# A change to a kernel

A Trainium2 kernel in raw Bass. Each change is traced through the code before it is run; then its result is given, and at the end why.

## The inputs

From the reference program:

~~~python
D_MODEL = 2048
BATCH = 1
SEQ = 256
DEPTH = 2
HEAD_DIM = 64
BLOCK = 128
GROUP_WIDTH = D_MODEL // 4
MIX_WIDTH = 4 * GROUP_WIDTH
ROPE_THETA = 10000.0
NEG_INF = -1e30
LN_EPS = 1e-5
RMS_EPS = 1e-5
A_HEADS = GROUP_WIDTH // HEAD_DIM
A_KV_HEADS = 2
SWA_WINDOW = 128
B_HEADS = GROUP_WIDTH // (2 * HEAD_DIM)
B_VDIM = 2 * HEAD_DIM
C_HEADS = GROUP_WIDTH // HEAD_DIM
DILATION_PAIRS = ((128, 1), (512, 4), (2048, 16))
D_HEADS = GROUP_WIDTH // HEAD_DIM
IDX_HEADS = 8
IDX_DIM = 64
DSA_TOPK_MAX = 256
PEER_HEADS = 8
PEER_TOPK = 16
N_KEYS = 128
N_EXPERTS = N_KEYS * N_KEYS
PEER_QDIM = 256
PEER_HALF = PEER_QDIM // 2
PEER_BLOCK = 128
ALPHA = (2 * DEPTH) ** 0.25
BETA = (8 * DEPTH) ** -0.25
VALUE_SLOTS = (2, 5, 8, 11)
IN_WIDTH = sum(IN_SPLITS)
kernel_name = 'hybrid_headgroup_swa_diff_dilated_dsa_peer_deepnorm'
_drawn_inputs = setup_inputs
def setup_inputs(seed: int = 0) -> dict:
    key = jax.random.key(seed)
    ks = jax.random.split(key, 14)
    f = jnp.float32
    offsets = np.concatenate([[0], np.cumsum(IN_SPLITS)])
    col_scale = np.ones((IN_WIDTH,), np.float32)
    for slot in VALUE_SLOTS:
        col_scale[offsets[slot]:offsets[slot + 1]] = BETA
    x = jax.random.normal(ks[0], (BATCH, SEQ, D_MODEL), f)
    w_in = jax.random.normal(ks[1], (DEPTH, D_MODEL, IN_WIDTH), f) * (D_MODEL ** -0.5) * jnp.asarray(col_scale)
    attn_sinks = 0.5 * jax.random.normal(ks[2], (DEPTH, A_HEADS), f)
    diff_lambda = 0.1 * jax.random.normal(ks[3], (DEPTH, 4, HEAD_DIM), f)
    diff_norm_g = 1.0 + 0.02 * jax.random.normal(ks[4], (DEPTH, B_VDIM), f)
    w_out = jax.random.normal(ks[5], (DEPTH, MIX_WIDTH, D_MODEL), f) * (MIX_WIDTH ** -0.5) * BETA
    ln1_g = 1.0 + 0.02 * jax.random.normal(ks[6], (DEPTH, D_MODEL), f)
    ln1_b = 0.02 * jax.random.normal(ks[7], (DEPTH, D_MODEL), f)
    peer_wq = jax.random.normal(ks[8], (DEPTH, D_MODEL, PEER_HEADS * PEER_QDIM), f) * (D_MODEL ** -0.5)
    peer_keys = jax.random.normal(ks[9], (DEPTH, PEER_HEADS, 2, N_KEYS, PEER_HALF), f) * (PEER_HALF ** -0.5)
    peer_u = jax.random.normal(ks[10], (DEPTH, N_EXPERTS, D_MODEL), f) * (D_MODEL ** -0.5)
    peer_v = jax.random.normal(ks[11], (DEPTH, N_EXPERTS, D_MODEL), f) * BETA * (PEER_HEADS ** -0.5)
    ln2_g = 1.0 + 0.02 * jax.random.normal(ks[12], (DEPTH, D_MODEL), f)
    ln2_b = 0.02 * jax.random.normal(ks[13], (DEPTH, D_MODEL), f)
    return {'x': x, 'w_in': w_in, 'attn_sinks': attn_sinks, 'diff_lambda': diff_lambda,
            'diff_norm_g': diff_norm_g, 'w_out': w_out, 'ln1_g': ln1_g, 'ln1_b': ln1_b,
            'peer_wq': peer_wq, 'peer_keys': peer_keys, 'peer_u': peer_u, 'peer_v': peer_v,
            'ln2_g': ln2_g, 'ln2_b': ln2_b}
def setup_inputs(seed=0):
    import zlib
    import numpy as np
    out = dict(_drawn_inputs(seed))
    spreads = {}
    factors = {'attn_sinks': 8.0, 'diff_lambda': 5.29, 'diff_norm_g': 7.636}
    for name, (base, spread) in spreads.items():
        noise = np.random.default_rng([zlib.crc32(name.encode()), seed]).standard_normal(out[name].shape)
        drawn = base * np.exp(spread * noise) if base else spread * noise
        out[name] = __import__('jax').numpy.asarray(drawn.astype(out[name].dtype))
    for name, factor in factors.items():
        out[name] = (out[name] * factor).astype(out[name].dtype)
    return out
~~~

## The kernel

This version passes the check below. Parts that the changes do not touch are left out, as marked.

~~~python
from contextlib import ExitStack
import math
import numpy as np
import concourse.bass as bass
from concourse import mybir
F32 = mybir.dt.float32
F32R = mybir.dt.float32r
U32 = mybir.dt.uint32
ALU = mybir.AluOpType
ACT = mybir.ActivationFunctionType
AX = mybir.AxisListType.X
P = 128
DEPTH, D, L = 2, 2048, 256
NB = L // P
DC = D // P
W = 512
HD = 64
HALF = HD // 2
TILE = 2048
HT = TILE // 2
NRAW, NSPLIT = 4, 4
BODY = 2 * NRAW
# ... lines 23 to 28 left out
PH, PK, NKEY = 8, 16, 128
# ... lines 30 to 67 left out
    items, at = score_items()
# ... lines 69 to 98 left out
def build(nc, x_in, w_in, w_out, wq, keys, u_t, v_t, ln, sinks, lamp, subg, layer_consts,
          rope, masks, eye, iota, ln_cols, out):
    ITEMS, ITEM_AT = score_items()
# ... lines 102 to 109 left out
    a_dram = nc.dram_tensor("gates_scratch", [NKEY, P, P], F32, kind="Internal").ap()
    g_dram = nc.dram_tensor("gelu_scratch", [NKEY, P, L], F32, kind="Internal").ap()
    with ExitStack() as ctx:
        def sb(name, shape, dt=F32):
            return ctx.enter_context(nc.sbuf_tensor(name, shape, dt))
        x = sb("x", [P, NB, D])
        xhl = sb("xhl", [P, DC, 2, L], F32R)
        xh, xl = xhl[:, :, 0, :], xhl[:, :, 1, :]
        raw = [sb(f"raw{i}", [P, TILE]) for i in range(NRAW)]
# ... lines 119 to 124 stand in the diff
        par = sb("par", [P, 8 + 128 + 4])
        st = sb("st", [P, 3, NB * N_HEAD_ITEMS])
        small = sb("small", [P, 96])
        key_cols = [small[:, 64 + i * 4:68 + i * 4] for i in range(2)]
        stats = sb("stats", [P, NB, 4, 6])
        norm = sb("norm", [P, NB, 5])
        cols_1, cols_2 = sb("cols_1", [P, 2, DC]), sb("cols_2", [P, 2, DC])
        sel = sb("sel", [P, 3, NB, NSEL])
        sel_t = sb("sel_t", [P, 3, L])
        gelu_out = [sb(f"gelu_out{i}", [P, L]) for i in range(2)]
        key_now = sb("key_now", [P, 2, NKEY])
        cand = sb("cand", [P, PK * PK])
# ... lines 137 to 154 left out
        qk_t, at = region(0, 32, L)
        vals, at = region(at, NB, V_END)
        ln2_gb, _ = region(16 * L, 2, D)
        mixed_t, at = region(at, 8, L)
        mixed_b, at = region(at, NB, W)
        bias_causal, at = region(at, L)
        bias_swa, at = region(at, L)
        bias_dil, at = region(at, L)
        trig, at = region(at, 2 * NB, 2, HD)
        assert at <= 16384
        ln_gb, at = region(0, 2, D)
        q_t, at = region(at, 2 * PH, L)
        keys_sb, at = region(at, 2 * PH, NKEY)
        assert at <= 16384
        gates = arena[:, :].rearrange("p (i t) -> p i t", t=P)
        pm = [scr[:, i * HEAD_COLS:(i + 1) * HEAD_COLS] for i in range(4)]
        ra = [scr[:, 2304 + b * W:2304 + (b + 1) * W] for b in range(NB)]
        rb = scr[:, 3328:3328 + W]
        turn_f = [scr[:, i * 2 * L:(i + 1) * 2 * L] for i in range(3)]
        probs_t_b = [arena[:, 1024 + h * HEAD_COLS:1024 + (h + 1) * HEAD_COLS] for h in range(4)]
        sel_flat = sel.rearrange("p a b n -> p (a b n)")
        probs_t = [at[:, i * HEAD_COLS:(i + 1) * HEAD_COLS] for at in (scr[:, 1536:2304], sel_flat) for i in range(2)]
# ... lines 177 to 180 left out
        sel_t_flat = sel_t.rearrange("p a t -> p (a t)")
        iscore = [sel_t_flat[:, c] for c in block_cols]
        bias_dsa = [sel_t_flat[:, HEAD_COLS:2 * HEAD_COLS][:, c] for c in block_cols]
        lamp_b = cand[:, 0:4 * HD]
        key_s = [scr[:, b * 2048:(b + 1) * 2048].rearrange("p (a n) -> p a n", n=NKEY) for b in range(NB)]
        TG = 4
# ... lines 187 to 205 stand in the diff
        first_in = [ctx.enter_context(nc.semaphore(f"first_in{i}")) for i in range(NRAW)]
        def turn_bank(r, k):
            if r == 1:
                return bank[13 - k] if k >= 6 else bank[4 + k % 2]
            return bank[4 + k % 4]
        def own_value(kind):
# ... lines 212 to 215 left out
        def sem(name):
            shared.append(ctx.enter_context(nc.semaphore(name)))
            return shared[-1]
        rope_parts, roped, v_stored = sem("rope_parts"), sem("roped"), sem("v_stored")
        staged, staged_read = sem("staged"), sem("staged_read")
        irelu, iacc = sem("irelu"), sem("iacc")
        summed_up, weighted = sem("summed_up"), sem("weighted")
        scored, masked_done = sem("scored"), sem("masked_done")
        exp_done, sink_exp, mixed_probs = sem("exp_done"), sem("sink_exp"), sem("mixed_probs")
        pv_done, head_out = sem("pv_done"), sem("head_out")
        rms_sum, rms_root, rms_scaled = sem("rms_sum"), sem("rms_root"), sem("rms_scaled")
        lam_sum, lam_exp = sem("lam_sum"), sem("lam_exp")
        cleared = ctx.enter_context(nc.semaphore("cleared"))
        prev = None
        with nc.Block() as block:
            for layer in range(DEPTH):
                def sem(name):
                    return ctx.enter_context(nc.semaphore(f"{name}_{layer}"))
                raw_in = [sem(f"raw_in{i}") for i in range(NRAW)]
                hi_done, lo_done, half_used = sem("hi_done"), sem("lo_done"), sem("half_used")
                par_in, mask_in = sem("par_in"), sem("mask_in")
                turned, turn_hi, turn_lo = sem("turned"), sem("turn_hi"), sem("turn_lo")
                out_evac = sem("out_evac")
                ln_in, ln_var, ln_root, ln_factors = sem("ln_in"), sem("ln_var"), sem("ln_root"), sem("ln_factors")
                normed_act, normed_dve = sem("normed_act"), sem("normed_dve")
                turn_full, b0_done = sem("turn_full"), sem("b0_done")
                cols_in = sem("cols_in")
                keys_in, q_stored = sem("keys_in"), sem("q_stored")
                keyed, keys_stored = sem("keyed"), sem("keys_stored")
                key_copied, key_read = sem("key_copied"), sem("key_read")
                gate_arg, gate_exp, routed = sem("gate_arg"), sem("gate_exp"), sem("routed")
# ... lines 247 to 252 stand in the diff
                gelu_stored = [sem(f"gelu_stored{i}") for i in range(2)]
                gelu_got = [sem(f"gelu_got{i}") for i in range(4)]
                gate_got = [sem(f"gate_got{i}") for i in range(4)]
                prod_done, ah_done, al_done = sem("prod_done"), sem("ah_done"), sem("al_done")
                y_done = sem("y_done")
                dve_step = sem("dve_step")
                def of_layer(t):
                    s = t[bass.ds(layer, 1)]
# ... lines 261 to 265 left out
                def _(sp):
                    if layer == 0:
# ... lines 268 to 274 left out
                        sp.dma_start(iota_k[:], iota.partition_broadcast(P)).then_inc(iota_in, 16)
# ... lines 276 to 288 left out
                    sp.dma_start(sinks_b, sinks[bass.ds(layer, 1)].partition_broadcast(P)).then_inc(par_in, 16)
                    sp.dma_start(lamp_b, lamp[bass.ds(layer, 1)].partition_broadcast(P)).then_inc(par_in, 16)
                    sp.dma_start(subg_b, subg[bass.ds(layer, 1)].partition_broadcast(P)).then_inc(par_in, 16)
                    sp.dma_start(trig.rearrange("p a b c -> p (a b c)"), rope).then_inc(par_in, 16)
                    sp.dma_start(cols_1[:], ln_cols[bass.ds(layer, 1), 0].rearrange("a p c n -> (a p) c n")).then_inc(cols_in, 16)
# ... lines 294 to 298 left out
                    sp.dma_start(lay_b, layer_consts[bass.ds(layer, 1)].partition_broadcast(P)).then_inc(par_in, 16)
# ... lines 300 to 309 left out
                    sp.wait_ge(gate_evac, STEPS)
                    with sp.Fori(0, PIECES // NRAW) as i:
                        for j in range(NRAW):
                            load(tiles(u_t), AT_U, i + (2 * quarter + 1), j)
                            row = i * (NRAW * ROWS) + j * ROWS
                            sp.dma_start(a_dram[bass.ds(row, ROWS)].rearrange("i p t -> p i t"),
                                         gates[:, bass.ds(row, ROWS), :]).then_inc(gates_out, 16)
# ... lines 317 to 320 left out
                    def side(m, j, first=False):
                        if not first:
                            sp.wait_ge(prod_done, m - 3)
                        sp.dma_start(gelu_in[j], g_dram[bass.ds(m, 1)].rearrange("a p t -> (a p) t")).then_inc(gelu_got[j], 16)
                        sp.dma_start(gate_in[j], a_dram[bass.ds(m, 1)].rearrange("a p t -> (a p) t")).then_inc(gate_got[j], 16)
# ... lines 326 to 343 left out
                    sp.dma_start(cols_2[:], ln_cols[bass.ds(layer, 1), 1].rearrange("a p c n -> (a p) c n")).then_inc(cols_in, 16)
# ... lines 345 to 350 left out
                def _(pe):
# ... lines 352 to 372 left out
                    def turned_for(r, src, kc):
                        for k in {0: (0, 1, 2, 3), 1: (4, 5), 2: (6, 7)}.get(kc, ()):
                            turn_step(r, src, k)
                        pe.wait_ge(turn_lo, r * (DC // 2) + kc + 1)
# ... lines 377 to 403 left out
                    def scores(pair):
# ... lines 405 to 410 left out
                        for b in range(NB):
                            for n in pair:
                                qp, kp, half = score_operands(*ITEMS[n])
# ... lines 414 to 475 left out
                    for t in range(N_SLOTS):
# ... lines 477 to 490 left out
                        else:
                            pe.wait_ge(turn_lo, DC // 2 + t - AT_OUT + 1)
# ... lines 493 to 506 left out
                    for g in range(D // W):
                        if g >= 2:
                            pe.wait_ge(q_summed, 4 * (g - 1))
                        for kc in range(HPG):
# ... lines 511 to 513 left out
                            for j in range(4):
                                q_bank = bank[4 * (g % 2) + j]
                                at = [slice(c4 * W + j * P, c4 * W + (j + 1) * P) for c4 in range(KC)]
                                last = both_parts(q_bank, [hi[kc % NSPLIT][:, i] for i in at], [lo[kc % NSPLIT][:, i] for i in at],
# ... lines 518 to 520 left out
                    for b in range(NB):
                        for k in range(4):
                            pe.wait_ge(q_summed, max(12, 4 * k + 4) if b == 0 else 16)
                            for j in range(4):
                                last = pe.matmul(bank[4 * b + k][:, j * P:(j + 1) * P], q_t[:, 4 * k + j, b * P:(b + 1) * P],
                                                 keys_sb[:, 4 * k + j, :], start=True, stop=True)
                            last.then_inc(keyed, 1)
                    def hidden(i, j, first=False):
                        pe.wait_ge(lo_done, i * BODY + (AT_U + j + 1))
                        if j % 2 == 0 and not first:
                            pe.wait_ge(summed, i * NRAW + (j // 2 - 1))
                        h = bank[j // 2 % 2]
                        at = [slice(c8 * P, (c8 + 1) * P) for c8 in range(DC // 2)]
                        last = both_parts(h, [hi[j % NSPLIT][:, i] for i in at], [lo[j % NSPLIT][:, i] for i in at],
                                          range(j % 2 * (DC // 2), (j % 2 + 1) * (DC // 2)))
# ... lines 536 to 548 stand in the diff
                            for j in range(BODY):
                                hidden(0, j, first=j < 4)
                        with pe.Fori(2 * b * quarter + (b == 0), (2 * b + 1) * quarter) as i:
                            for j in range(BODY):
                                hidden(i, j)
                        for j in range(BODY):
                            hidden((2 * b + 1) * quarter, j)
                            if j == 4:
                                pe.wait_ge(routed, b + 1)
                                for k in range(3):
                                    last = pe.transpose(bank[2][:, k * P:(k + 1) * P], sel[:, k, b, :], ident[:])
# ... lines 560 to 573 stand in the diff
                            y = bank[4 * b + 2 * (j % 2) + q][:]
                            vh, vl = hi[j % NSPLIT][:, q * W:(q + 1) * W], lo[j % NSPLIT][:, q * W:(q + 1) * W]
                            pe.matmul(y, a_h, vh, start=start, stop=False)
                            pe.matmul(y, a_h, vl, start=False, stop=False)
                            last = pe.matmul(y, a_l, vh, start=False, stop=stop)
                        return last
                    def gather(i, j, start=False):
                        m, half = j // 2, j % 2
                        pe.wait_ge(lo_done, i * BODY + (AT_V + j + 1))
                        if half == 0:
# ... lines 584 to 590 left out
                    with pe.Fori(1, N_V // BODY - 1) as i:
# ... lines 592 to 607 left out
                def _(act):
                    def split_hi(at, i, j, first=False):
# ... lines 610 to 615 left out
                        if not first:
                            act.wait_ge(half_used, i * BODY + (at + j + 1 - NSPLIT))
                        half = raw[j // 2][:, (j % 2) * HT:(j % 2 + 1) * HT]
                        act.activation(hi[j % NSPLIT][:], half, ACT.Copy).then_inc(hi_done, 1)
                    def turn_high(r, k):
                        if r == 1 and k < 4:
                            act.wait_ge(head_out, 2 * k + 2)
                            act.wait_ge(half_used, AT_IN + N_IN - HPG + k + 1)
                            act.activation(xh[:, 2 * k:2 * k + 2, :], mixed_t[:, 2 * k:2 * k + 2, :], ACT.Copy).then_inc(turn_hi, 1)
# ... lines 625 to 627 left out
                        else:
                            act.wait_ge(turned, {0: k + 1, 1: DC // 2 + k - 3, 2: DC // 2 + 2 + k + 1}[r])
                        if r == 1:
                            act.activation(xh[:, 2 * k:2 * k + 2, :], turn_bank(r, k)[:].rearrange("p (a b) -> p a b", a=2),
                                           ACT.Copy).then_inc(turn_hi, 1)
                            return
                        cols = cols_1 if r else cols_2
                        if k % 2 == 0:
                            if k >= 2:
                                act.wait_ge(turn_lo, r * (DC // 2) + k - 1)
# ... lines 638 to 642 left out
                            act.wait_ge(turn_full, (DC // 4) * (r // 2) + k // 2 + 1)
                            act.activation(xh[:, 2 * k:2 * k + 2, :], turn_f[0][:].rearrange("p (a b) -> p a b", a=2),
                                           ACT.Copy).then_inc(turn_hi, 1)
# ... lines 646 to 650 left out
                    def store_rope(r, b):
                        act.wait_ge(staged, TURN_NO["rope", r, b] + 1)
                        act.activation(qk_t[:, 4 * r:4 * r + 4, b * P:(b + 1) * P],
                                       bank[6][:].rearrange("p (a b) -> p a b", a=4), ACT.Copy).then_inc(staged_read, 1)
                    def store_probs(kind, h):
# ... lines 656 to 665 left out
                        act.activation(dst, bank[6][:, 0:HEAD_COLS], ACT.Copy).then_inc(staged_read, 1)
                    def store_v(g, at):
                        act.wait_ge(half_used, AT_IN + HPG * (g + 1))
                        for b in range(NB):
                            act.activation(vals[:, b, at:at + W], bank[2 * (g % 2) + b][:], ACT.Copy).then_inc(v_stored, 1)
                    def store_q_group(g):
                        act.wait_ge(half_used, AT_WQ + HPG * (g + 1))
                        for j in range(4):
                            act.activation(q_t[:, 4 * g + j, :], bank[4 * (g % 2) + j][:, L:2 * L], ACT.Copy).then_inc(q_stored, 1)
# ... lines 675 to 677 left out
                    def normalize(k, b, qs):
                        act.wait_ge(ln_factors, k * NB + b + 1)
                        for q in qs:
                            cols = x[:, b, q * W:(q + 1) * W]
                            act.activation(cols, cols, ACT.Identity, bias=norm[:, b, 4:5], scale=norm[:, b, 3:4]).then_inc(normed_act, 1)
# ... lines 683 to 702 left out
                    def relu(n):
# ... lines 704 to 706 left out
                        act.activation(pm[n % 4], bank[4 + n % 2][:, 0:HEAD_COLS], ACT.Relu).then_inc(irelu, 1)
                    def exps(n):
                        kind, h, part = ITEMS[n]
                        for b in range(NB):
                            i = NB * head_item(n) + b
                            cols = pm[n % 4][:, block_cols[b]]
# ... lines 713 to 718 left out
                    def weigh(n):
# ... lines 720 to 723 left out
                        for b in range(NB):
                            i = NB * head_item(n) + b
                            cols = pm[n % 4][:, block_cols[b]]
                            act.activation(cols, cols, ACT.Identity, scale=st[:, 2, i:i + 1]).then_inc(weighted, 1)
# ... lines 728 to 781 left out
                    for m in range(6, N_WQ):
                        split_hi(AT_WQ, m // BODY, m % BODY)
                        if m >= BODY and m % BODY == NSPLIT - 1:
                            store_q_group(m // BODY - 1)
                    for j in range(NSPLIT - 1):
                        split_hi(AT_U, 0, j)
                    store_q_group(3)
                    split_hi(AT_U, 0, NSPLIT - 1)
                    for k in range(8):
                        act.wait_ge(keyed, k + 1)
                        act.activation(key_s[k // 4][:, 4 * (k % 4):4 * (k % 4) + 4, :],
                                       bank[k][:].rearrange("p (a n) -> p a n", a=4), ACT.Copy).then_inc(keys_stored, 1)
                    def take_cross(i, m, rounds, first=False):
                        act.wait_ge(half_used, i * BODY + (AT_U + 2 * m + 2))
                        if not first:
                            act.wait_ge(gelu_stored[m % 2], rounds * 16)
                        act.activation(gelu_out[m % 2][:], bank[m % 2][:, L:2 * L], ACT.Copy).then_inc(crossed, 1)
                    def gelu(i, m):
                        act.wait_ge(summed, i * NRAW + (m + 1))
                        act.activation(gelu_out[m % 2][:], gelu_out[m % 2][:], ACT.Gelu).then_inc(gelu_done, 1)
                        act.wait_ge(gelu_done, i * NRAW + (m + 1))
# ... lines 803 to 815 stand in the diff
                        ahead = j + NSPLIT
                        if not last or ahead < BODY:
                            split_hi(AT_U, i + ahead // BODY, ahead % BODY)
                        else:
                            split_hi(AT_V, 0, ahead % BODY)
                        if j % 2 == 0 and not (first and j == 0):
                            gelu(i, j // 2 - 1)
                        if last and j == BODY - 1:
                            gelu(i, j // 2)
                    for b in range(NB):
                        if b == 0:
                            for j in range(BODY):
                                half_body(0, j, first=True)
                        with act.Fori(2 * b * quarter + (b == 0), (2 * b + 1) * quarter) as i:
                            for j in range(BODY):
                                half_body(i, j)
                        for j in range(BODY):
                            half_body((2 * b + 1) * quarter, j)
                            if j == 1:
                                act.wait_ge(gate_arg, b + 1)
                                act.activation(sel[:, 2, b, :], sel[:, 2, b, :], ACT.Exp).then_inc(gate_exp, 1)
                            if j == 4:
                                act.wait_ge(sel_turned, b + 1)
                                act.activation(sel_t[:, :, b * P:(b + 1) * P], bank[2][:, 0:3 * P].rearrange("p (s t) -> p s t", s=3),
# ... lines 840 to 854 stand in the diff
                    for j in range(BODY):
                        half_body(4 * quarter - 1, j, last=True)
                        if j == BODY - 2:
                            a_high(0, 0)
                    def second_body(i, j, last=False):
# ... lines 860 to 862 left out
                        ahead = j + NSPLIT
# ... lines 864 to 866 left out
                    with act.Fori(0, N_V // BODY - 1) as i:
# ... lines 868 to 872 left out
                def _(pool):
# ... lines 874 to 879 left out
                    for r in range(N_ROPED):
                        for b in range(NB):
                            pool.wait_ge(rope_parts, NB * r + b + 1)
                            if r != G_MIX:
                                pool.tensor_tensor(ra[b], ra[b], rb, ALU.add).then_inc(roped, 1)
                            else:
                                dup = ra[b].rearrange("p (h r e) -> p h r e", r=2, e=HD)
                                cos_part = rb[:, 0:4 * HD].rearrange("p (h e) -> p h e", e=HD)
                                sin_part = rb[:, 4 * HD:8 * HD].rearrange("p (h e) -> p h e", e=HD)
                                pool.tensor_tensor(dup[:, :, 0, :], cos_part, sin_part, ALU.add)
# ... lines 890 to 896 stand in the diff
                            last = pool.tensor_scalar(oh1[p][:, t, :], iota_k[:], key_cols[p][:, t:t + 1], None, ALU.is_equal)
                        last.then_inc(oh1_done, 1)
                        pool.sem_clear(cols_done)
                    pool.wait_ge(keys_stored, 8)
                    for b in range(NB):
                        def copy_keys(h):
                            pool.tensor_copy(key_now[:], key_s[b][:, bass.ds(h * 2, 2), :]).then_inc(key_copied, 1)
# ... lines 904 to 906 left out
                        with pool.Fori(1, PH) as h:
# ... lines 908 to 911 left out
                        first_keys(b * STEPS, 0, first=(b == 0))
                        first_keys(b * STEPS + 1, 1, first=(b == 0))
                        with pool.Fori(1, STEPS // 2) as i:
                            first_keys(i * 2 + b * STEPS, 0)
                            first_keys(i * 2 + (b * STEPS + 1), 1)
# ... lines 917 to 920 left out
                def _(dve):
                    step = [0]
                    def mark(ins):
                        step[0] += 1
                        ins.then_inc(dve_step, 1)
                        return step[0]
                    def own(n):
                        dve.wait_ge(dve_step, n)
                    def split_lo(at, i, j):
                        dve.wait_ge(hi_done, i * BODY + (at + j + 1))
                        half = raw[j // 2][:, (j % 2) * HT:(j % 2 + 1) * HT]
                        dve.tensor_tensor(lo[j % NSPLIT][:], half, hi[j % NSPLIT][:].bitcast(F32), ALU.subtract).then_inc(lo_done, 1)
                    def turn_low(r, k):
                        dve.wait_ge(turn_hi, r * (DC // 2) + k + 1)
# ... lines 935 to 940 left out
                        elif r != 1:
                            cols = cols_1 if r else cols_2
# ... lines 943 to 948 left out
                        dve.tensor_tensor(xl[:, two, :], full[:].rearrange("p (a b) -> p a b", a=2), xh[:, two, :].bitcast(F32),
                                          ALU.subtract).then_inc(turn_lo, 1)
                    def rotate(r, b):
# ... lines 952 to 969 left out
                        dve.tensor_tensor(s[:, :, HALF:HD], src[:, :, 0:HALF], sin[:, :, HALF:HD], ALU.mult).then_inc(rope_parts, 1)
                    def onto_residual(b, q, src):
                        cols = x[:, b, q * W:(q + 1) * W]
# ... lines 973 to 979 left out
                    def factors(k, b):
                        dve.wait_ge(ln_root, k * NB + b + 1)
                        own(mark(dve.reciprocal(norm[:, b, 3:4], norm[:, b, 2:3])))
                        dve.scalar_tensor_tensor(out=norm[:, b, 4:5], in0=norm[:, b, 0:1], scalar=-1.0, in1=norm[:, b, 3:4],
                                                 op0=ALU.mult, op1=ALU.mult).then_inc(ln_factors, 1)
                    def normalize(b, qs):
                        for q in qs:
                            cols = x[:, b, q * W:(q + 1) * W]
# ... lines 988 to 1012 left out
                    def affine(n, rows):
                        if n < NB * D // W:
                            q, b = n // NB, n % NB
                            cols = x[:, b, q * W:(q + 1) * W]
                            ahead = mark(dve.tensor_tensor(cols, cols, rows[:, 0, q * W:(q + 1) * W], ALU.mult))
                        if n:
                            q, b = (n - 1) // NB, (n - 1) % NB
                            cols = x[:, b, q * W:(q + 1) * W]
# ... lines 1021 to 1045 left out
                    def indexer_add(h):
                        dve.wait_ge(irelu, h + 1)
                        for b in range(NB):
# ... lines 1049 to 1052 left out
                            dve.scalar_tensor_tensor(out=iscore[b], in0=pm[h % 4][:, block_cols[b]], scalar=iw[:, h:h + 1],
                                                     in1=iscore[b] if h else bias_causal[:, L - K:L], op0=ALU.mult,
                                                     op1=ALU.add if h else ALU.subtract).then_inc(iacc, 1)
# ... lines 1056 to 1082 left out
                    def row_max(n):
# ... lines 1084 to 1086 left out
                        for b in range(NB):
# ... lines 1088 to 1091 left out
                            dve.tensor_tensor_reduce(out=pm[n % 4][:, block_cols[b]], in0=bank[4 + n % 2][:, block_cols[b]], in1=bias,
                                                     scale=1.0, scalar=small[:, 32 + h:33 + h] if kind == "A" else -TAKEN,
                                                     op0=ALU.add, op1=ALU.min, accum_out=st[:, 0, i:i + 1]).then_inc(masked_done, 1)
                    def row_sums(n):
# ... lines 1096 to 1106 left out
                        first = i - NB
                        own(mark(dve.reciprocal(st[:, 2, first:i + NB], st[:, 1, first:i + NB])))
                        plus, minus = pm[(n - 1) % 4], pm[n % 4]
                        for b in range(NB):
                            cols = minus[:, block_cols[b]]
                            scaled_minus = mark(dve.tensor_scalar(cols, cols, st[:, 2, i + b:i + b + 1], neg_lam, ALU.mult, ALU.mult))
                        own(scaled_minus)
                        for b in range(NB):
                            cols = plus[:, block_cols[b]]
                            dve.scalar_tensor_tensor(out=cols, in0=cols, scalar=st[:, 2, first + b:first + b + 1],
                                                     in1=minus[:, block_cols[b]], op0=ALU.mult, op1=ALU.add).then_inc(mixed_probs, 1)
                    def take_out(kind, h):
# ... lines 1119 to 1125 left out
                        dve.tensor_copy(mixed_t[:, h + (4 if kind == "D" else 0), :], bank[7][:, 0:L]).then_inc(head_out, 1)
                    def rms_scale():
                        dve.wait_ge(rms_root, 1)
                        own(mark(dve.reciprocal(small[:, 40:48], small[:, 48:56])))
                        for j in range(8):
                            h, b = j // 2, j % 2
                            cols = mixed_b[:, b, 2 * HD * h:2 * HD * (h + 1)]
                            dve.scalar_tensor_tensor(out=cols, in0=cols, scalar=small[:, 40 + j:41 + j], in1=subg_b, op0=ALU.mult,
                                                     op1=ALU.mult).then_inc(rms_scaled, 1)
# ... lines 1135 to 1180 left out
                    def sum_q_group(g):
                        for j in range(4):
                            dve.wait_ge(q_stored, 4 * g + j + 1)
                            dve.tensor_tensor(q_t[:, 4 * g + j, :], bank[4 * (g % 2) + j][:, 0:L], q_t[:, 4 * g + j, :],
                                              ALU.add).then_inc(q_summed, 1)
                    def add_cross(i, m):
                        dve.wait_ge(crossed, i * NRAW + (m + 1))
                        dve.tensor_tensor(gelu_out[m % 2][:], bank[m % 2][:, 0:L], gelu_out[m % 2][:], ALU.add).then_inc(summed, 1)
# ... lines 1189 to 1213 left out
                    def route_body(i, b, h):
# ... lines 1215 to 1234 left out
                        for j in range(BODY):
# ... lines 1236 to 1250 left out
                            elif j == 3:
# ... lines 1252 to 1254 left out
                                top8(cand[:], top_v[:, 0, :], top_i[:, 0, :], 0)
                            elif j == 4:
                                drop8(cand[:], top_v[:, 0, :])
                                top8(cand[:], top_v[:, 0, :], top_i[:, 0, :], 8)
                            elif j == 5:
                                then(dve.tensor_copy(sel[:, 2, b, bass.ds(h * PK, PK)], top_v[:, 0, :]))
# ... lines 1261 to 1265 left out
                    def gate_weights(b):
                        top_s = sel[:, 2, b, :].rearrange("p (h k) -> p h k", k=PK)
                        own(mark(dve.tensor_copy(small[:, 40:48], top_s[:, :, 0])))
                        dve.tensor_tensor(top_s, top_s, small[:, 40:48].unsqueeze(2).to_broadcast([P, PH, PK]),
                                          ALU.subtract).then_inc(gate_arg, 1)
                    def gate_sums(b):
                        top_s = sel[:, 2, b, :].rearrange("p (h k) -> p h k", k=PK)
                        dve.wait_ge(gate_exp, b + 1)
                        own(mark(dve.reduce_sum(small[:, 48:56], top_s, AX)))
# ... lines 1275 to 1288 stand in the diff
                        if not first:
                            dve.wait_ge(al_done, i * NRAW + (m - 1))
                        dve.tensor_tensor(prod[m % 2][:, 0:P], gelu_in[m][:, 0:P], gate_in[m], ALU.mult)
                        dve.tensor_tensor(prod[m % 2][:, P:L], gelu_in[m][:, P:L], gates[:, i * NRAW + m, :] if isinstance(i, int)
                                          else gates[:, bass.ds(i * NRAW + m, 1), :].rearrange("p a t -> p (a t)"),
                                          ALU.mult).then_inc(prod_done, 1)
                    def a_low(i, m):
                        dve.wait_ge(ah_done, i * NRAW + (m + 1))
                        dve.tensor_tensor(al[m % 2], prod[m % 2], ah[m % 2].bitcast(F32), ALU.subtract).then_inc(al_done, 1)
                    def build_split(i, b, j, last=False):
                        ahead = j + NSPLIT
                        if j % 2:
                            add_cross(i + (2 * b + 1) * quarter, j // 2)
                        if b == NB - 1 and last and ahead >= BODY:
# ... lines 1303 to 1314 stand in the diff
                            build_split(0, b, j)
                            if j == 2:
# ... lines 1317 to 1324 stand in the diff
                                dve.wait_ge(gate_evac, NB * STEPS)
                                product(0, 0, first=True)
                                product(0, 1, first=True)
                                a_low(0, 0)
                            build_split(quarter - 1, NB - 1, j, last=True)
                    dve.wait_ge(iota_in, 16)
                    for b in range(NB):
# ... lines 1332 to 1342 stand in the diff
                            m = j // 2
                            if j % 2 == 0 and not (last and m + 2 >= NRAW):
                                product(i + (m + 2) // NRAW, (m + 2) % NRAW)
                            if j % 2 == 0 and not (last and m + 1 >= NRAW):
                                a_low(i + (m + 1) // NRAW, (m + 1) % NRAW)
                            ahead = j + NSPLIT
                            if not last or ahead < BODY:
                                split_lo(AT_V, i + ahead // BODY, ahead % BODY)
                    with dve.Fori(0, N_V // BODY - 1) as i:
                        second_body(i)
                    second_body(N_V // BODY - 1, last=True)
                    own(scaled["all"])
                prev = {"y_done": y_done, "cols_in": cols_in, "ln_in": ln_in, "prod_done": prod_done}
            final = {n: ctx.enter_context(nc.semaphore(f"final_{n}")) for n in ("step", "var", "root", "ready", "stored")}
# ... lines 1357 to 1362 left out
            def _(dve):
                step = [0]
                def mark(ins):
                    step[0] += 1
                    ins.then_inc(final["step"], 1)
                    return step[0]
                def own(n):
                    dve.wait_ge(final["step"], n)
# ... lines 1371 to 1471 left out
~~~

## The check

Each version is built for the chip and then run in the instruction-level simulator with its race detector on. The run must end, and the outputs must be finite and agree with the reference within bounds. A version can fail by a data race, a semaphore race, a deadlock, NaN or inf, wrong values, a read of memory that it has not written, or a refusal by the build. The simulator fills memory that was never written with NaN and refuses most reads of bytes that still belong to an earlier tile.

## Change 1, to the kernel above

~~~diff
--- before.py
+++ after.py
@@ -119,6 +119,7 @@
         hi = [sb(f"hi{i}", [P, HT], F32R) for i in range(NSPLIT)]
         lo = [sb(f"lo{i}", [P, HT], F32R) for i in range(NSPLIT)]
         arena = sb("arena", [P, 16384])
+        SCR_OFFSET = 4 * (NB * D + 2 * DC * L + NRAW * TILE + 2 * NSPLIT * HT + 16384)
         scr = sb("scr", [P, 4096])
         ident = sb("ident", [P, P])
         iota_k = sb("iota_k", [P, NKEY])
@@ -187,19 +188,25 @@
         STEPS = P // TG
         quarter = N_U // BODY // 4
         assert quarter == PH and STEPS == quarter * NRAW
-        STEP_OF = {0: 0, 1: 1, 3: 2, 4: 3, 6: 4, 7: 5}
+        STEP_OF = {0: 0, 1: 1, 3: 2, 5: 3, 6: 4}
+        PAIRS_AT = {0: 1, 1: 2, 3: 3, 5: 4, 6: 5}
+        LOW_AT = {1: 0, 2: 1, 4: 2, 6: 3, 7: 4}
         PER_BODY = len(STEP_OF)
         BUILD = (STEPS - 2) // PER_BODY
-        assert 2 + BUILD * PER_BODY == STEPS and BUILD < quarter - 1
+        assert 2 + BUILD * PER_BODY == STEPS and BUILD % 2 == 0 and BUILD < quarter
         PIECES = 16
         ROWS = NKEY // PIECES
-        oh1 = [scr[:, i * 512:(i + 1) * 512].rearrange("p (t n) -> p t n", n=NKEY) for i in range(2)]
-        oh2 = [scr[:, 1024 + i * 512:1024 + (i + 1) * 512].rearrange("p (t n) -> p t n", n=NKEY)
-               for i in range(2)]
+        one_hots = nc.alloc_sbuf_tensor_at("one_hots", [P, 2048], F32R, offset=SCR_OFFSET)
+        oh1 = [one_hots[:, i * 512:(i + 1) * 512].rearrange("p (t n) -> p t n", n=NKEY) for i in range(2)]
+        oh2 = one_hots[:, 1024:2048].rearrange("p (t r n) -> p t r n", r=2, n=NKEY)
+        shares = cand[:, 0:2 * P].rearrange("p (r t) -> p r t", r=2)
         gelu_in = [scr[:, 2048 + i * L:2048 + (i + 1) * L] for i in range(4)]
         gate_in = [scr[:, 3072 + i * P:3072 + (i + 1) * P] for i in range(4)]
         prod = [scr[:, 3584 + i * L:3584 + (i + 1) * L] for i in range(2)]
-        bank = [ctx.enter_context(nc.psum_tensor(f"bank{i}", [P, W], F32)) for i in range(8)]
+        upper = ctx.enter_context(nc.psum_tensor("upper", [P, 4 * W], F32))
+        bank = [ctx.enter_context(nc.psum_tensor(f"bank{i}", [P, W], F32)) for i in range(4)]
+        bank += [upper[:, i * W:(i + 1) * W] for i in range(4)]
+        pair_gates = [upper[:, p * 2 * W:(p + 1) * 2 * W].rearrange("p (t r i) -> p r t i", r=2, i=NKEY) for p in range(2)]
         eye_in, iota_in = (ctx.enter_context(nc.semaphore(n)) for n in ("eye_in", "iota_in"))
         x_got = [ctx.enter_context(nc.semaphore(f"x_got{i}")) for i in range(2)]
         prepared = ctx.enter_context(nc.semaphore("prepared"))
@@ -247,6 +254,7 @@
                 route_step = sem("route_step")
                 sel_turned, sel_stored = sem("sel_turned"), sem("sel_stored")
                 oh1_done, oh2_done, gate_mm, gate_evac = sem("oh1_done"), sem("oh2_done"), sem("gate_mm"), sem("gate_evac")
+                gate_high = sem("gate_high")
                 gates_out, cols_done = sem("gates_out"), sem("cols_done")
                 q_summed = sem("q_summed")
                 crossed, summed, gelu_done = sem("crossed"), sem("summed"), sem("gelu_done")
@@ -536,13 +544,14 @@
                         last.then_inc(half_used, 1)
                     def gate_step(s, p, first=False):
                         pe.wait_ge(oh1_done, s + 1)
-                        pe.wait_ge(oh2_done, s + 1)
                         if not first:
                             pe.wait_ge(gate_evac, s - 1)
-                        for t in range(TG):
-                            last = pe.matmul(bank[4 + p][:, t * P:(t + 1) * P], oh1[p][:, t, :], oh2[p][:, t, :],
-                                             start=True, stop=True)
-                        last.then_inc(gate_mm, 1)
+                        for half in range(2):
+                            pe.wait_ge(oh2_done, s * 2 + (half + 1))
+                            for t in range(2):
+                                last = pe.matmul(bank[4 + 2 * p + half][:, t * 2 * P:(t + 1) * 2 * P], oh1[p][:, 2 * half + t, :],
+                                                 oh2[:, 2 * half + t, :, :].rearrange("p r n -> p (r n)"), start=True, stop=True)
+                            last.then_inc(gate_mm, 1)
                     pe.wait_ge(keys_stored, 8)
                     for b in range(NB):
                         if b == 0:
@@ -560,14 +569,15 @@
                                 last.then_inc(sel_turned, 1)
                             if j >= 6:
                                 gate_step(b * STEPS + j - 6, j % 2, first=(b == 0))
-                        with pe.Fori(1, 1 + BUILD) as i:
-                            for j in range(BODY):
-                                hidden(i + (2 * b + 1) * quarter, j)
-                                if j in STEP_OF:
-                                    gate_step(i * PER_BODY + (b * STEPS + 2 - PER_BODY + STEP_OF[j]), STEP_OF[j] % 2)
-                        with pe.Fori(1 + BUILD, quarter) as i:
-                            for j in range(BODY):
-                                hidden(i + (2 * b + 1) * quarter, j)
+                        with pe.Fori(0, BUILD // 2) as i:
+                            for odd in range(2):
+                                for j in range(BODY):
+                                    hidden(i * 2 + ((2 * b + 1) * quarter + 1 + odd), j)
+                                    if j in STEP_OF:
+                                        at = 2 + PER_BODY * odd + STEP_OF[j]
+                                        gate_step(i * (2 * PER_BODY) + (b * STEPS + at), at % 2)
+                        for j in range(BODY):
+                            hidden((2 * b + 2) * quarter - 1, j)
                     def products(b, j, slot, start=False, stop=False, qs=(0, 1)):
                         a_h, a_l = ah[slot][:, b * P:(b + 1) * P], al[slot][:, b * P:(b + 1) * P]
                         for q in qs:
@@ -803,13 +813,13 @@
                         act.dma_start(g_dram[bass.ds(i * NRAW + m, 1)].rearrange("a p t -> (a p) t"), gelu_out[m % 2][:]
                                       ).then_inc(gelu_stored[m % 2], 16)
                     def place_gates(s, col, p, b):
-                        act.wait_ge(gate_mm, s + 1)
+                        act.wait_ge(gate_mm, s * 2 + 2)
                         if b:
                             act.wait_ge(gates_out, 16 * PIECES)
                         else:
                             act.wait_ge(keyed, 8)
                         act.activation(gates.rearrange("p i t -> p t i")[:, bass.ds(col, TG), :],
-                                       bank[4 + p][:].rearrange("p (t i) -> p t i", t=TG), ACT.Copy).then_inc(gate_evac, 1)
+                                       pair_gates[p][:, 0], ACT.Copy).then_inc(gate_high, 1)
                     def half_body(i, j, first=False, last=False):
                         if j % 2:
                             take_cross(i, j // 2, i * 2 + j // 2 // 2, first=first and j < 4)
@@ -840,15 +850,16 @@
                                                ACT.Copy).then_inc(sel_stored, 1)
                             if j >= 6:
                                 place_gates(b * STEPS + j - 6, (j - 6) * TG, j % 2, b)
-                        with act.Fori(1, 1 + BUILD) as i:
+                        with act.Fori(0, BUILD // 2) as i:
+                            for odd in range(2):
+                                for j in range(BODY):
+                                    half_body(i * 2 + ((2 * b + 1) * quarter + 1 + odd), j)
+                                    if j in STEP_OF:
+                                        at = 2 + PER_BODY * odd + STEP_OF[j]
+                                        place_gates(i * (2 * PER_BODY) + (b * STEPS + at), i * (2 * PER_BODY * TG) + at * TG, at % 2, b)
+                        if b == 0:
                             for j in range(BODY):
-                                half_body(i + (2 * b + 1) * quarter, j)
-                                if j in STEP_OF:
-                                    at = 2 - PER_BODY + STEP_OF[j]
-                                    place_gates(i * PER_BODY + (b * STEPS + at), i * (PER_BODY * TG) + at * TG, STEP_OF[j] % 2, b)
-                        with act.Fori(1 + BUILD, quarter - (b == 1)) as i:
-                            for j in range(BODY):
-                                half_body(i + (2 * b + 1) * quarter, j)
+                                half_body(2 * quarter - 1, j)
                     def a_high(i, m):
                         act.wait_ge(prod_done, i * NRAW + (m + 1))
                         act.activation(ah[m % 2], prod[m % 2], ACT.Copy).then_inc(ah_done, 1)
@@ -890,7 +901,7 @@
                                 pool.tensor_tensor(dup[:, :, 1, :], cos_part, sin_part, ALU.add).then_inc(roped, 1)
                     def first_keys(s, p, first=False):
                         if not first:
-                            pool.wait_ge(gate_mm, s - 1)
+                            pool.wait_ge(gate_mm, s * 2 - 2)
                         pool.tensor_copy(key_cols[p], sel_t[:, 0, bass.ds(s * TG, TG)]).then_inc(cols_done, 1)
                         pool.wait_ge(cols_done, 1)
                         for t in range(TG):
@@ -1275,14 +1286,25 @@
                         own(mark(dve.reciprocal(small[:, 56:64], small[:, 48:56])))
                         dve.tensor_tensor(top_s, top_s, small[:, 56:64].unsqueeze(2).to_broadcast([P, PH, PK]),
                                           ALU.mult).then_inc(routed, 1)
-                    def second_keys(s, p, first=False):
-                        if not first:
-                            dve.wait_ge(gate_mm, s - 1)
-                        for t in range(TG):
-                            col = s * TG + t
-                            last = dve.tensor_scalar(oh2[p][:, t, :], iota_k[:], sel_t[:, 1, bass.ds(col, 1)],
-                                                     sel_t[:, 2, bass.ds(col, 1)], ALU.is_equal, ALU.mult)
-                        last.then_inc(oh2_done, 1)
+                    def split_shares(b):
+                        gate = sel_t[:, 2, b * P:(b + 1) * P]
+                        own(mark(dve.tensor_copy(cand[:, 0:P].bitcast(F32R), gate)))
+                        own(mark(dve.tensor_tensor(cand[:, P:2 * P], gate, cand[:, 0:P], ALU.subtract)))
+                    def second_keys(b, s, first=False):
+                        for half in range(2):
+                            if not first:
+                                dve.wait_ge(gate_mm, s * 2 + (2 * b * STEPS + half - 1))
+                            for t in range(2 * half, 2 * half + 2):
+                                col = s * TG + t
+                                last = dve.scalar_tensor_tensor(
+                                    out=oh2[:, t], in0=iota_k[:].unsqueeze(1).to_broadcast([P, 2, NKEY]),
+                                    scalar=sel_t[:, 1, bass.ds(col + b * P, 1)],
+                                    in1=shares[:, :, bass.ds(col, 1)].to_broadcast([P, 2, NKEY]), op0=ALU.is_equal, op1=ALU.mult)
+                            last.then_inc(oh2_done, 1)
+                    def add_low(b, s, p):
+                        dve.wait_ge(gate_high, s + (b * STEPS + 1))
+                        cols = gates.rearrange("p i t -> p t i")[:, bass.ds(s * TG, TG), :]
+                        dve.tensor_tensor(cols, cols, pair_gates[p][:, 1], ALU.add).then_inc(gate_evac, 1)
                     def product(i, m, first=False):
                         dve.wait_ge(gelu_got[m], i * 16 + 16)
                         dve.wait_ge(gate_got[m], i * 16 + 16)
@@ -1303,12 +1325,13 @@
                             split_lo(AT_V, 0, ahead % BODY)
                         else:
                             split_lo(AT_U, i + (2 * b + 1) * quarter + ahead // BODY, ahead % BODY)
-                    STEP_AHEAD = {1: -2, 2: -1, 4: 0, 5: 1, 6: 2, 7: 3}
-                    def build_body(i, b, steps=STEP_AHEAD):
+                    def build_body(i, b, step, odd, last=False):
                         for j in range(BODY):
                             build_split(i, b, j)
-                            if j in steps:
-                                second_keys(i * PER_BODY + (b * STEPS + STEP_AHEAD[j]), STEP_AHEAD[j] % 2)
+                            if j in LOW_AT:
+                                add_low(b, step + LOW_AT[j], (PER_BODY * odd + LOW_AT[j]) % 2)
+                            if j in PAIRS_AT and not (last and PAIRS_AT[j] == PER_BODY):
+                                second_keys(b, step + PAIRS_AT[j])
                     def first_build_body(b):
                         gate_weights(b)
                         for j in range(BODY):
@@ -1317,8 +1340,13 @@
                                 gate_sums(b)
                             if j == 4:
                                 dve.wait_ge(sel_stored, b + 1)
-                            if j >= 4:
-                                second_keys(b * STEPS + j - 4, j % 2, first=(b == 0 and j < 6))
+                                split_shares(b)
+                                second_keys(b, 0, first=(b == 0))
+                            if j == 6:
+                                second_keys(b, 1)
+                        add_low(b, 0, 0)
+                        add_low(b, 1, 1)
+                        second_keys(b, 2)
                     def last_build_body():
                         for j in range(BODY):
                             if j == BODY - 1:
@@ -1332,11 +1360,14 @@
                         with dve.Fori(0, PH) as h:
                             route_body(h + 2 * b * quarter, b, h)
                         first_build_body(b)
-                        with dve.Fori(1, BUILD) as i:
-                            build_body(i, b)
-                        build_body(BUILD, b, steps=(1, 2, 4, 5))
-                        with dve.Fori(1 + BUILD, quarter - (b == 1)) as i:
-                            build_body(i, b, steps=())
+                        with dve.Fori(0, BUILD // 2 - 1) as i:
+                            for odd in range(2):
+                                build_body(i * 2 + (1 + odd), b, i * (2 * PER_BODY) + (2 + PER_BODY * odd), odd)
+                        build_body(BUILD - 1, b, STEPS - 2 * PER_BODY, 0)
+                        build_body(BUILD, b, STEPS - PER_BODY, 1, last=True)
+                        if b == 0:
+                            for j in range(BODY):
+                                build_split(quarter - 1, b, j)
                     last_build_body()
                     def second_body(i, last=False):
                         for j in range(BODY):
~~~

### Trace

1. The diff, hunk by hunk.
- Hunk 1: new constant `SCR_OFFSET`, a byte sum of the tensors allocated before `scr`.
- Hunk 2: `STEP_OF` has 5 entries; new `PAIRS_AT`, `LOW_AT`; `oh1`/`oh2` move to a new F32R tensor `one_hots` [P, 2048] placed at `SCR_OFFSET`; `shares` views `cand[:, 0:256]`; banks 4 to 7 become slices of `upper`; new view `pair_gates`.
- Hunk 3: new semaphore `gate_high`.
- Hunk 4: PE `gate_step` runs two halves into `bank[4 + 2 * p + half]`, with two `gate_mm` increments per step.
- Hunk 5: PE build loop, 3 trips of 2 bodies, then one plain body.
- Hunks 6 and 7: ACT `place_gates` waits for `s * 2 + 2`, reads `pair_gates[p][:, 0]` and increments `gate_high`; loop reshaped.
- Hunk 8: Pool waits for `gate_mm >= s * 2 - 2`.
- Hunk 9: DVE `split_shares`, new `second_keys`, and `add_low`, which increments `gate_evac`.
- Hunks 10 to 12: DVE `build_body`, `first_build_body` and the loops.

2. Constants. STEPS = 128/4 = 32, quarter = 8, PER_BODY = 5, BUILD = 30/5 = 6. The assert holds: 2 + 30 = 32, 6 is even, 6 < 8.

3. Address of `one_hots`. The element sum is 4096 + 8192 + 8192 + 8192 + 16384 = 45056, so `SCR_OFFSET` = 180224 bytes, and the tensor covers [180224, 188416). This equals the start of `scr` only if `x` sits at byte 0 of the partition with no padding.
- Does it? The Trainium skill, "SBUF — State Buffer", states that 16 KiB of each trn2 partition is reserved as DMA-descriptor scratch, leaving about 208 KiB. It does not say at which end the reserve lies.
- Reserve at the top: `one_hots` overlays `scr[:, 0:2048]`, the columns the old `oh1`/`oh2` used.
- Reserve at the bottom: `arena` spans [131072, 196608) and `one_hots` falls on arena elements 12288 to 14335, which are `gates` rows i = 96 to 111.
- The printed lines never read the address of `scr`, so nothing closes this question.

4. Consequence of the second case. `place_gates` writes `gates.rearrange("p i t -> p t i")[:, bass.ds(col, TG), :]`, all 128 values of i, rows 96 to 111 included. ACT does this for step 0 after `gate_mm >= 2`. Pool writes `oh1[1]` for step 1 with `first=True`, PE reads it in `gate_step(1)`, and DVE writes `oh2` for step 1 after `gate_mm >= 1`. None of these waits on `gate_high`, and ACT waits on none of them. The accesses would overlap unordered on every schedule, and the gates would be corrupted as well.

5. Consequence of the first case. The bytes were last written as `key_s[0]` under the name `scr`. Under the new name every byte is written before it is read: Pool writes `oh1[p][:, t, :]` for all t, and DVE writes `oh2[:, t]` with both r. In the next layer `scr` users such as `pm`, `turn_f` and `key_s` are written before they are read, as far as printed. `key_s[1]` lies in columns 2048 to 4095, outside `one_hots`. Pool's wait ahead of `first_keys` is in the left-out lines 908 to 911.

6. Step counts. PE `at` = 2 + 5·odd + {0..4} plus 10i runs over 2 to 31 for i = 0..2. The parity `at % 2` matches s because 10i and 32b are even. Bodies: for b = 0, 8, 9 to 14, 15; for b = 1, 24, 25 to 30, 31. ACT runs the same steps, body 15 for b = 0, and body 31 as the final `last=True` body. DVE `add_low` covers 0, 1, then step + 0..4 with step = 2, 7, 12, 17, 22, 27. `second_keys` covers 0, 1, 2, then step + 1..5, with 32 skipped by `last`. Each block gives 32 `gate_evac` and 64 `oh2_done` increments, which matches `wait_ge(gate_evac, STEPS)` and `NB * STEPS`.

7. Single-buffered `oh2`. `second_keys(b, s)` half h waits for `gate_mm >= 2S + h - 1`, with S = 32b + s. Step S−1 increments to 2S−1 after half 0 and 2S after half 1, so each half waits for the matmuls that read it. For b = 1, s = 0 the values are 63 and 64, reached in block 0. Pool's `2S - 2` is the end of step S−2, the last reader of `oh1[p]`. Both reuses are ordered.

8. PSUM banks. Parity p uses banks 4+2p and 5+2p. PE waits for `gate_evac >= S - 1`, which is `add_low(S - 2)`, and that follows ACT's read through `gate_high`. ACT and DVE therefore read the same banks in turn. Steps 0 and 1 with `first` come after `pe.wait_ge(keys_stored, 8)`, which covers the key reads of banks 4 to 7. Each matmul writes 256 columns with `start=True, stop=True`, inside one bank. The view `(t r i)` puts global t = 2·half + t at column 256t, as the matmuls write. The later `products` into banks 4 to 7 depend on `a_low(0, 0)`, issued after `dve.wait_ge(gate_evac, NB * STEPS)`.

9. Deadlock? In the first body DVE issues `second_keys(b, 1)` at j = 6. It needs PE `gate_step(0)` at j = 6, after `hidden` j = 6, whose `split_lo` was issued four slots earlier. The `summed` it needs comes from `add_cross` at j = 3. `add_low(0)` and `add_low(1)` need ACT's `place_gates` at j = 6 and 7. ACT's `take_cross` at j = 7 needs PE `hidden` j = 7, which needs only earlier DVE work. In a build body DVE runs `second_keys(step + 1)` at j = 0 and needs PE `gate_step(step)` at j = 0, whose `oh2` and `add_low(step - 2)` were issued in the previous body. At j = 6 `second_keys(step + 5)` needs step + 4, run by PE at j = 6 after `add_low(step + 2)` at j = 4. No cycle appears.

10. `shares`. `own(mark(...))` orders both `split_shares` writes before their readers. The mark counts stay valid outside loops, since the `Fori` bodies printed here add no `mark`. In `second_keys`, `col = s * TG + t` is block-local for `shares` and gets `b * P` added for `sel_t`. The next `route_body` writes `cand` after the last `second_keys` on the same engine; its waits are left out.

11. Operand legality. `scalar_tensor_tensor` has `iota_k`, `shares` and the `sel_t` scalar all starting at partition 0. `add_low` takes one PSUM input. Pool now writes an F32R output into `oh1`; the Trainium skill does not say whether that is allowed. A tensor placed over a live allocation could also be refused by the builder, which the printed lines do not settle. The 0/1 values of `oh1` are exact.

12. Weighing. Counts, semaphores and banks close in steps 6 to 10. The open access is `one_hots`, whose address is a hand sum from byte 0 that ignores the 16 KiB reserve, and no printed line ties it to `scr`. If the reserve lies below `x`, the overlap with `gates` rows 96 to 111 gives unordered ACT writes against Pool, DVE and PE accesses, met at the first gate step and ahead of wrong values. A build refusal of the placement or of Pool's F32R output ranks second, and a pass needs `x` at byte 0. The forecast is a data race.

Verdict before the run: it fails with a data race (chance of passing: 24 in 100).

### Result

The version read memory that it had not written, or went out of bounds.

~~~text
RuntimeError: Attempt to read data for sbuf tensor one_hots_49 (id: 42) accessed memory that's potentially conflicting with
  - arena (line 114, 
~~~

## Trying a fix

Step 3 found it: `SCR_OFFSET` counts from byte 0, and the message names `arena`, not only `scr`'s intended bytes, under `one_hots_49`; the rest is cut. The view must follow `scr` itself, so a bitcast of `scr` replaces the hand-summed address.

~~~diff
--- before.py
+++ after.py
@@ -120,5 +120,4 @@
         lo = [sb(f"lo{i}", [P, HT], F32R) for i in range(NSPLIT)]
         arena = sb("arena", [P, 16384])
-        SCR_OFFSET = 4 * (NB * D + 2 * DC * L + NRAW * TILE + 2 * NSPLIT * HT + 16384)
         scr = sb("scr", [P, 4096])
         ident = sb("ident", [P, P])
@@ -197,5 +196,5 @@
         PIECES = 16
         ROWS = NKEY // PIECES
-        one_hots = nc.alloc_sbuf_tensor_at("one_hots", [P, 2048], F32R, offset=SCR_OFFSET)
+        one_hots = scr[:, 0:2048].bitcast(F32R)
         oh1 = [one_hots[:, i * 512:(i + 1) * 512].rearrange("p (t n) -> p t n", n=NKEY) for i in range(2)]
         oh2 = one_hots[:, 1024:2048].rearrange("p (t r n) -> p t r n", r=2, n=NKEY)
~~~

The one-hots then lie in columns 0 to 2047 of `scr` wherever it is placed, clear of `arena`, with no added space and no second owner of the bytes. The writers still output F32R through the view, as `split_shares` does on `cand`. The main risk is a build refusal, because other instructions write the same `scr` bytes as F32 and the matmul reads them as F32R. A fault hidden behind the first is the smaller risk. Chance of passing: 50 in 100.

The patched version was refused by the build.

~~~text
DOES NOT COMPILE: [INTERNAL_ERROR] [NCC_INLA001] Unhandled exception with message: === BIR verification failed ===
Reason: Instruction output is consumed by FP32r matmult I-3681 but is not rounded to FP32r
Instruction: I-5713
Opcode: Activation
Instruction Source: (Activation: I-5713)Source Kernel "kernel:"File "kernel.py",line 648
Output index: 0
Argument AP:
Access Pattern: [[4096,128],[1,256]]
Offset: 0
Memory Location: {scr}@SB<0,196736>(128x16384)#Internal DebugInfo: <scr||[128, 4096]>
~~~

### A second try, on top of the first

The run shows that the first cause stands, but its patch fell short: the build refuses the bitcast. It follows the memory location, so an F32 `Activation` into `scr` (pattern offset 0, 256 columns) counts as a producer for the F32R matmul I-3681, unrounded. A separate F32R tensor over those bytes is therefore needed. The message also gives the missing address: `{scr}@SB<0,196736>`. The hand sum is 4 * 45056 = 180224, so 16512 bytes precede `x`: 16384 plus 128. At 180224, `one_hots` covered `arena` elements 12256 to 14303. Restoring the tensor with 16512 added to the sum gives 196736, exactly the start of `scr`; adding only the 16 KiB reserve would still leave 128 bytes in `arena`.

~~~diff
--- before.py
+++ after.py
@@ -120,4 +120,5 @@
         lo = [sb(f"lo{i}", [P, HT], F32R) for i in range(NSPLIT)]
         arena = sb("arena", [P, 16384])
+        SCR_OFFSET = 16512 + 4 * (NB * D + 2 * DC * L + NRAW * TILE + 2 * NSPLIT * HT + 16384)
         scr = sb("scr", [P, 4096])
         ident = sb("ident", [P, P])
@@ -196,5 +197,5 @@
         PIECES = 16
         ROWS = NKEY // PIECES
-        one_hots = scr[:, 0:2048].bitcast(F32R)
+        one_hots = nc.alloc_sbuf_tensor_at("one_hots", [P, 2048], F32R, offset=SCR_OFFSET)
         oh1 = [one_hots[:, i * 512:(i + 1) * 512].rearrange("p (t n) -> p t n", n=NKEY) for i in range(2)]
         oh2 = one_hots[:, 1024:2048].rearrange("p (t r n) -> p t r n", r=2, n=NKEY)
~~~

Now `one_hots` covers bytes 196736 to 204927, columns 0 to 2047 of `scr`, and touches neither `arena` nor `key_s[1]`. All its named writers output F32R, so the rounding rule should hold. Every one-hot byte is written before its read, as are the printed `scr` views of the next layer. The risk is that the simulator objects to any overlap of two live tensors, or that an ordering fault was hidden; a pass is likelier. Chance of passing: 75 in 100.

The patched version passed the check.

The pass shows that the corrected address satisfies the build and the simulator; the patched version was not run on a chip. The patch cures the overlap with `arena` and keeps the F32R one-hots, the split shares and the schedule. The overlay on `scr` stands, so two names over the same bytes are not refused as such. The messages print the address of `scr` alone; that the 16512 bytes lie ahead of `x` is inferred. The second try called a separate tensor over those bytes needed; the runs show only that it works where the bitcast was refused. The literal `16512` remains tied to the allocator's base: another base, or a tensor added ahead of `scr`, would bring the slip back at `SCR_OFFSET`.

## Why change 1 failed

The check's own rule decides: most reads of bytes that still belong to another tensor are refused, and the message names `arena` under `one_hots`. The message as printed does not say which read it was. Before the change `oh1` and `oh2` were slices of `scr`, so their place followed the allocator and no sum could go wrong.

With the same layout a chip would be harmed too (not run): one-hot writes for later steps overwrite gates that `place_gates` and `add_low` have already placed.

The trace in hindsight. Steps 3 and 4 found the cause; the class went wrong in step 12: "the overlap with `gates` rows 96 to 111 gives unordered ACT writes against Pool, DVE and PE accesses, met at the first gate step". It assumed unchecked that the race detector would report first, and never ranked the refused read.

`nc.alloc_sbuf_tensor_at("one_hots", ...)` makes a second name over live `arena` bytes, so a write under one name followed by a read under the other meets that refusal. Step 5 applied the by-name test only to the `scr` case.

Step 3 weighed only two positions of the 16 KiB reserve and left out the 128 bytes more, so both of its addresses for `arena` are off, and the `gates` rows touched are 95 to 111, the first and the last in part. The refusals that step 11 raised, of the placement or of Pool's F32R output, did not occur: both stand in the patched version, which settles nothing about the chip.

To carry over. When a change places an SBUF tensor at a hand-summed byte offset, check that the sum includes the allocator's base, and work out which tensor lies there if it does not. Where two names cover live bytes, follow each read back to the name that last wrote those bytes before calling the fault a race.
